# A change to a kernel

A Trainium2 kernel in raw Bass. Each change is traced through the code before it is run; then its result is given, and at the end why.

## The inputs

From the reference program:

~~~python
D_MODEL = 1024
BATCH = 1
SEQ = 256
DEPTH = 1
ATT_Q_HEADS = 8
ATT_KV_HEADS = 2
ATT_HEAD_DIM = 64
WINDOW = 128
ATT_BLOCK = 128
GLA_HEADS = 4
GLA_DK = 64
GLA_DV = 128
GLA_GATE_RANK = 16
GLA_GATE_NORMALIZER = 16.0
GLA_CHUNK = 64
N_EXPERTS = 32
TOP_K = 4
D_EXPERT = 1024
SWIGLU_LIMIT = 7.0
SWIGLU_ALPHA = 1.702
MOE_BLOCK = 128
NORM_EPS = 1e-6
ATT_WIDTH = ATT_Q_HEADS * ATT_HEAD_DIM
ATT_KV_WIDTH = ATT_KV_HEADS * ATT_HEAD_DIM
GLA_K_WIDTH = GLA_HEADS * GLA_DK
GLA_V_WIDTH = GLA_HEADS * GLA_DV
MIX_WIDTH = ATT_WIDTH + GLA_V_WIDTH
IN_SPLITS = (ATT_WIDTH, ATT_KV_WIDTH, ATT_KV_WIDTH, GLA_K_WIDTH, GLA_K_WIDTH, GLA_V_WIDTH, GLA_V_WIDTH, GLA_GATE_RANK)
IN_WIDTH = 2 * ATT_WIDTH + 2 * ATT_KV_WIDTH + 2 * GLA_K_WIDTH + 2 * GLA_V_WIDTH + GLA_GATE_RANK - ATT_WIDTH
HEAD_DIM = 64
NSA_HEADS = 4
NSA_W = NSA_HEADS * HEAD_DIM
NSA_CMP_LEN = 32
NSA_CMP_STRIDE = 16
NSA_CMP_HIDDEN = 256
NSA_SEL_BLOCK = 64
NSA_TOPN = 16
NSA_WINDOW = 512
MOBA_HEADS = 4
BIG = 1e9
def setup_inputs(seed=0):
    out = dict(first_inputs(seed))
    for name, value in second_inputs(seed + 1).items():
        if name != "x":
            out[name + "_2"] = value
    for name, value in third_inputs(seed + 2).items():
        if name != "x":
            out[name + "_3"] = value
    return out
def setup_inputs(seed=0):
    import zlib
    import numpy as np
    out = dict(_drawn_inputs(seed))
    spreads = {}
    factors = {'g_post_mix': 2.821,
     'g_post_ffn': 5.619,
     'sinks': 3.042,
     'b_mlp1': 4.62,
     'b_mlp2': 5.574,
     'c_3': 8.0,
     'w_ada_3': 8.0,
     'b_ada_3': 8.0,
     'norm1_3': 8.0,
     'norm2_3': 8.0,
     'w_in_3': 8.0,
     'w_ret_o_3': 8.0,
     'q_norm_3': 8.0,
     'kv_norm_3': 8.0,
     'w_uq_3': 8.0,
     'w_ukv_3': 8.0,
     'w_mla_o_3': 8.0,
     'w_out_3': 8.0,
     'w_grp_3': 8.0,
     'b_grp_3': 64.0,
     'w_exp_3': 8.0,
     'b_exp_3': 64.0,
     'w1_3': 8.0,
     'w3_3': 8.0,
     'w2_3': 8.0,
     'final_norm_3': 7.933}
    for name, (base, spread) in spreads.items():
        noise = np.random.default_rng([zlib.crc32(name.encode()), seed]).standard_normal(out[name].shape)
        drawn = base * np.exp(spread * noise) if base else spread * noise
        out[name] = __import__('jax').numpy.asarray(drawn.astype(out[name].dtype))
    for name, factor in factors.items():
        out[name] = (out[name] * factor).astype(out[name].dtype)
    return out
~~~

## The kernel

This version passes the check below. Parts that the changes do not touch are left out, as marked.

~~~python
from contextlib import ExitStack
import numpy as np
import concourse.bass as bass
from concourse import mybir
F32 = mybir.dt.float32
ALU = mybir.AluOpType
ACT = mybir.ActivationFunctionType
AX = mybir.AxisListType
P = 128
S = 256
NT = S // P
D = 1024
KT = D // P
E1, F1 = 32, 1024
# ... lines 15 to 20 left out
SLOTS = 3
SLAB = 4096
BANK = 512
# ... lines 24 to 26 left out
C1 = 32
STRIPS1 = 4
PASSES = E1 + TOP1 * S // C1
C3 = 32
JOBS = 4
QUADS = E3 // JOBS
# ... lines 33 to 36 left out
THROUGH, OF_PASS = 1, 1 + E1
END1 = OF_PASS + PASSES + 2
# ... lines 39 to 41 left out
WORK_COLUMNS = QUAD_OF + PASSES3 + 2
NIOTA = 96
BLK, PART = 16, 4
NBLK, NPART = S // BLK, BLK // PART
# ... lines 46 to 57 left out
    first, end, first_slab, release, product, slab = {}, {}, {}, [], 0, 0
# ... lines 59 to 65 left out
        end[name] = product
# ... lines 67 to 105 left out
GVSLOTS = 3
# ... lines 107 to 113 left out
def build(nc, I, out, rel_scratch):
    first, end, first_slab, release = product_plan()
    landed = landed_plan()
    with ExitStack() as ctx:
        def sb(name, shape):
            return ctx.enter_context(nc.sbuf_tensor(name, shape, F32))
        def sem(name):
            return ctx.enter_context(nc.semaphore(name))
        ring = sb("ring", [P, SLOTS, SLAB])
        X = sb("X", [P, NT, D])
        H = sb("H", [P, NT, D])
        HTY = sb("HTY", [P, SLAB])
# ... lines 126 to 134 stand in the diff
        decay = BIAS[:, 0:4, :]
        ropes = BIAS[:, 4:8, :]
        ident = sb("ident", [P, P])
        window = sb("window", [P, S])
        causal = sb("causal", [P, S])
        diag, same = sb("diag", [P, P]), sb("same", [P, P // BLK])
        heads2 = sb("heads2", [P, 2])
        ones = sb("ones", [P, S])
        tri = sb("tri", [P, P])
        work = ctx.enter_context(nc.sbuf_tensor("work", [P, WORK_COLUMNS], mybir.dt.int32))
# ... lines 145 to 149 left out
        stat = sb("stat", [P, 256])
        scr = sb("scr", [P, 13312])
        ps = ctx.enter_context(nc.psum_tensor("ps", [P, 8, BANK], F32))
        def shaped(v, shape):
            names = "abcd"[:len(shape)]
            if len(shape) == 1:
                return v
            return v.rearrange(f"p ({' '.join(names)}) -> p {' '.join(names)}",
                               **{k: s for k, s in zip(names, shape)})
        def carve(base, *shape):
# ... lines 160 to 165 stand in the diff
        conv_g, conv_b, hgrn_g = rows[:, 1024:1280], rows[:, 1280:1536], rows[:, 1536:1792]
        iota = rows[:, 1792:1792 + NIOTA]
        cvec = shaped(cols[:, 0:16], (2, KT))
        b_gate = cols[:, 16:18]
        conv_bias = cols[:, 18:20]
        tab = cols[0:33, 24:32]
        cmp_pe = shaped(cols[:, 32:64], (2, 16))
        csil = shaped(cols[:, 64:80], (2, KT))
# ... lines 174 to 179 left out
        onehot = Y[0:33, 1, BANK:2 * BANK]
        slab_landed = [sem(f"slab_landed{i}") for i in range(SLOTS)]
        product_ready, product_free = sem("product_ready"), sem("product_free")
# ... lines 183 to 189 stand in the diff
        x_landed, stored = sem("x_landed"), sem("stored")
        dve_step, act_step = sem("dve_step"), sem("act_step")
        var_ready, std_ready = sem("var_ready"), sem("std_ready")
        cond_ready, h1_ready, loglog_ready = (sem(n) for n in ("cond_ready", "h1_ready", "loglog_ready"))
        mix_ready, h2_ready, route_shift, route_exp, gates_ready = (sem(n) for n in (
# ... lines 195 to 205 stand in the diff
        m3_landed = [sem(f"m3_landed{i}") for i in range(6)]
        x1_ready, blocks_ready, conv_gated, conv_ready, convln_ready, keep_ready, log_ready = (sem(n) for n in (
            "x1_ready", "blocks_ready", "conv_gated", "conv_ready", "convln_ready", "keep_ready", "log_ready"))
        y2_ready, relu_ready, x2_ready, u1_ready, cq_ready, rope_ready = (sem(n) for n in (
            "y2_ready", "relu_ready", "x2_ready", "u1_ready", "cq_ready", "rope_ready"))
        ret_scores, ret_decayed, ret_out, ret_copied, ret_ready, mlarope_ready = (sem(n) for n in (
            "ret_scores", "ret_decayed", "ret_out", "ret_copied", "ret_ready", "mlarope_ready"))
        ret_gated, merge_ready, u2_ready, final_ready, mla_ready, convsilu_ready = (sem(n) for n in (
            "ret_gated", "merge_ready", "u2_ready", "final_ready", "mla_ready", "convsilu_ready"))
        att = {n: sem("att_" + n) for n in (
            "scores", "scores_read", "shift", "probs", "turned", "turned_copied", "out", "out_read", "sink")}
        lin = {n: sem("lin_" + n) for n in (
# ... lines 218 to 221 left out
        ada_bias = [scr[0:6 * D // P, col:col + P] for col in (6144, 5120)]
        ada_quarters = carve(6272, P), carve(5248, P)
        Q1, AV = carve(0, 4, S), carve(1024, NT, P)
# ... lines 225 to 244 stand in the diff
        LQ = carve(6400, 2, NBLK, BLK)
        GLA_AT = carve(12032, 4, S), carve(4608, 4, P)
        GLA_LD, HG_LD = carve(10496, 2, PART, S), carve(5376, 2, PART, S)
        flat_h = H.rearrange("p a d -> p (a d)")
        QS, LQS = shaped(flat_h[:, 0:768], (2, 3, 2, NBLK * PART)), shaped(flat_h[:, 768:1152], (2, 3, NBLK, PART))
        OFFS = shaped(flat_h[:, 1152:1280], (4, P // BLK, PART))
        KS = shaped(HTY[:, 0:1536], (3, 2, S))
# ... lines 252 to 344 left out
        def _(sp):
            at = [0]
            def slab():
                s = at[0]
                at[0] += 1
                if s >= SLOTS:
                    sp.wait_ge(product_ready, release[s - SLOTS])
                return s
            def load(s, dst, src):
                sp.dma_start(dst, src).then_inc(slab_landed[s % SLOTS], 16)
# ... lines 355 to 358 left out
            with nc.allow_non_contiguous_dma("short vectors"):
                for dst, src in ((cvec[:, 0, :], I["c"][0].rearrange("(p k) -> p k", k=KT)),
                                 (cvec[:, 1, :], I["c_3"][0].rearrange("(p k) -> p k", k=KT)),
                                 (ada_bias[0], I["b_ada"][0].rearrange("(n c) -> n c", c=P)), (ident[:, :], I["c_ident"])):
                    sp.dma_start(dst, src).then_inc(first_landed, 16)
            sp.dma_start(X[:, :, :], I["x"][0].rearrange("(a p) n -> p a n", p=P)).then_inc(x_landed, 16)
            def ada_view(ap):
                return ap.rearrange("(p k) n -> p k n", k=KT)
            wide = list(range(0, 6 * D + 1, BANK))
            column_slabs(I["w_ada"][0], wide[:5], ada_view)
# ... lines 369 to 394 stand in the diff
            for kv in range(2):
                s = slab()
                load(s, slot(s, 16, S), kpn(I["nsa_cmp_w1_2"][0, kv]))
# ... lines 398 to 412 left out
            for grp in range(2):
# ... lines 414 to 416 left out
                for half in range(2):
                    dst = shaped(ring[:, s % SLOTS, 2304:3072], (3, 4, 64))[:, :, :, 32 * half:32 * half + 32]
# ... lines 419 to 430 left out
            def expert_slab(e, j):
                if j < 4:
                    sp.dma_start(m3_slabs[j][:, 0], pkn(w1[e + j])).then_inc(m3_landed[j], 16)
                    sp.dma_start(m3_slabs[j][:, 1], pkn(w3e[e + j])).then_inc(m3_landed[j], 16)
                else:
                    sp.dma_start(m3_slabs[j].rearrange("p (e k) n -> p e k n", e=2), w2[bass.ds(e + 2 * (j - 4), 2)].rearrange("e (p k) n -> p e k n", p=P))\
                        .then_inc(m3_landed[j], 16)
            sp.wait_ge(product_ready, end["out3"])
            for j in range(3):
                expert_slab(0, j)
            sp.wait_ge(u2_ready, NT)
            expert_slab(0, 3)
            sp.wait_ge(product_ready, end["route3"])
            expert_slab(0, 4)
            expert_slab(0, 5)
            sp.wait_ge(m3["counted"], 1)
            with sp.Fori(1, QUADS) as q:
                through = sp.value_load(work[0:1, bass.ds(q + (THROUGH3 - 1), 1)], min_val=1, max_val=PASSES3)
                sp.wait_ge(m3["up"], through)
                for j in range(4):
                    expert_slab(4 * q, j)
                sp.wait_ge(m3["down"], through)
                for j in (4, 5):
                    expert_slab(4 * q, j)
            sp.wait_ge(final_ready, 1)
            sp.dma_start(out[0].rearrange("(a p) n -> p a n", p=P), H[:, :, :]).then_inc(stored, 16)
            sp.wait_ge(stored, 16)
        @block.gpsimd
        def _(pool):
            n = [0]
            def const(dst, src):
                n[0] += 1
                pool.dma_start(dst, src).then_inc(consts_landed, 16)
            def row(ap):
                return ap.partition_broadcast(P)
            def vector(v):
                if v >= GVSLOTS:
                    pool.wait_ge(vec_used, v - GVSLOTS + 1)
                name = VECTORS[v]
                src = I[name] if name == "final_norm_3" else I[name][0]
                pool.dma_start(GV[:, v % GVSLOTS, :], row(src)).then_inc(vec_landed[v % GVSLOTS], 16)
# ... lines 472 to 503 left out
            for i, (area, value) in enumerate(((tab[32:33, :], 1.0), (ones[:, :], 1.0), (BD[:, :, :, :], 0.0),
                                               (QD[:, :, :, :, :], 0.0), (KC[:, :, :], 0.0))):
                pool.memset(area, value).then_inc(zeros_ready, 1)
                pool.wait_ge(zeros_ready, i + 1)
            pool.wait_ge(rel_stored, 16)
            rs = rel_scratch
            pool.dma_start(BIASR, bass.AP(rs.tensor, 0, [[1, P], [BANK, 8], [1, S]])).then_inc(rel_landed, 16)
            with nc.allow_non_contiguous_dma("every sixteenth distance"):
                for t in range(NT):
                    for h in range(4):
# ... lines 514 to 538 stand in the diff
            pool.dma_start(convrow, I["conv_dw_w_2"][0]).then_inc(block2_params_landed, 16)
# ... lines 540 to 547 stand in the diff
            for v in range(8, 11):
                vector(v)
        @block.tensor
        def _(pe):
# ... lines 552 to 556 left out
            def close(mm):
                mm.then_inc(product_ready, 1)
# ... lines 559 to 565 left out
            def turn(src, ready=None):
# ... lines 567 to 688 left out
            def linear_attention(n, KDb, LDb, AT, v, dv):
# ... lines 690 to 705 left out
                for i in range(NBLK):
                    pe.wait_ge(lin["keys"], NBLK * n + i + 1)
# ... lines 708 to 730 left out
            pe.wait_ge(zeros_ready, 5)
# ... lines 732 to 773 left out
            pe.wait_ge(mix_ready, 1)
            turn(Y)
            pe.wait_ge(product_free, end["mix1T"])
            wide_by_tile("out1")
# ... lines 778 to 791 left out
            def start_sums():
# ... lines 793 to 795 left out
                mm.then_inc(m1["gates_turned"], 1)
                pe.wait_ge(m1["gates_read"], 1)
# ... lines 798 to 802 left out
            def gather(n):
                pe.wait_ge(m1["pick"], n + 1)
                if not (isinstance(n, int) and n == 0):
                    pe.wait_ge(m1["gather_read"], n)
                for a in range(NT):
                    for q in range(STRIPS1):
                        mm = pe.matmul(ps[C1 * q:C1 * (q + 1), 3, 0:S], PICK[:, a, :], H[:, a, S * q:S * (q + 1)],
                                       start=a == 0, stop=a == NT - 1)
                mm.then_inc(m1["gather"], 1)
            def turn_tokens(n):
                pe.wait_ge(m1["slots_read"], n + 1)
                for i in range(2):
                    mm = pe.transpose(ps[:, 3, P * i:P * (i + 1)], XS[:, i:S:2], ident[:, :])
                mm.then_inc(m1["turn_tokens"], 1)
            def back(n):
                pe.wait_ge(m1["pick_back"], n + 1)
                for a in range(NT):
# ... lines 820 to 862 stand in the diff
                    for half in range(2):
                        r = slice(2 * C1 * half, 2 * C1 * (half + 1))
                        mm = pe.matmul(sum_bank(a, half), GPT[r, P * a:P * (a + 1)], YS[r, :], start=False, stop=last,
                                       skip_group_check=True)
# ... lines 867 to 899 stand in the diff
            turn(X)
            b = bank()
            for c in range(2):
# ... lines 903 to 907 left out
            w = slot(s, KT, BANK)
# ... lines 909 to 973 left out
            pe.wait_ge(mix_ready, 2)
# ... lines 975 to 1087 left out
            def gather(n):
                pe.wait_ge(m3["pick"], n + 1)
                if not (isinstance(n, int) and n <= 1):
                    pe.wait_ge(m3["down_read"], n - 1)
                for half in range(2):
                    for k in range(4):
                        mm = mm_k(ps[:, 2 + half, P * k:P * (k + 1)], lambda a: H[:, a, 4 * half + k:D:KT],
                                  lambda a: PICK3[:, a, :], NT)
                    mm.then_inc(m3["gather"], 1)
            def up(n, q):
                pe.wait_ge(m3["gather_read"], 2 * n + 2)
                for j in range(4):
                    pe.wait_ge(m3_landed[j], 32 * q + 32)
                for k in range(KT):
                    for t in range(JOBS):
                        mm = pe.matmul(ps[32 * t:32 * (t + 1), 0, :].rearrange("p (x f) -> p x f", x=2),
                                       XG3[:, k, C3 * t:C3 * (t + 1)], m3_slabs[t][:, :, k, :], start=k == 0, stop=k == KT - 1)
                mm.then_inc(m3["up"], 1)
            def scatter(n, last=False):
                pe.wait_ge(m3["back_read"], n + 1)
                pe.wait_ge(m3["down_read"], n + 1)
                for a in range(NT):
                    for half in range(2):
                        mm = pe.matmul(sum_bank(a, half), PT3[:, P * a:P * (a + 1)], YS3[:, BANK * half:BANK * (half + 1)],
                                       start=False, stop=last, skip_group_check=True)
                if last:
                    mm.then_inc(m3["sum"], 1)
            def turn_hidden(n):
                pe.wait_ge(m3["hidden"], n + 1)
                for c in range(2):
                    mm = pe.transpose(ps[:, 1, P * c:P * (c + 1)], aS3[:, c:F3:2], ident[:, :])
                mm.then_inc(m3["turn"], 1)
            def back(n):
                pe.wait_ge(m3["pick_back"], n + 1)
                pe.wait_ge(m3["turn_read"], n + 1)
                for a in range(NT):
                    mm = pe.transpose(ps[:, 1, S + P * a:S + P * (a + 1)], PICKG3[:, a, :], ident[:, :])
                mm.then_inc(m3["back"], 1)
            def down(n, q):
# ... lines 1127 to 1147 left out
            n_passes = pe.value_load(work[0:1, COUNT3:COUNT3 + 1], min_val=QUADS, max_val=PASSES3)
# ... lines 1149 to 1152 left out
        def _(act):
# ... lines 1154 to 1156 left out
            def step(ins):
                ins.then_inc(act_step, 1)
                steps[0] += 1
                act.wait_ge(act_step, steps[0])
# ... lines 1161 to 1165 left out
            def read(dst, src, func=ACT.Copy, **kw):
                act.activation(dst, src, func, **kw).then_inc(product_free, 1)
# ... lines 1168 to 1228 left out
            def linear_attention(n, cum, KDb, dst, dv):
                act.wait_ge(lin["queries"], n + 1)
                for i in range(1, NBLK):
                    if i >= 2:
                        act.wait_ge(lin["keys_used"], NBLK * n + i - 1)
# ... lines 1234 to 1238 left out
                for a in range(NT):
                    act.activation(dst[:, a, :], ps[:, 4 + a, 0:4 * dv], ACT.Copy).then_inc(lin["read"], 1)
            def log_sigmoid_part(dst, src):
                step(act.activation(dst, src, ACT.Abs))
                step(act.activation(dst, dst, ACT.Exp, scale=-1.0))
                act.activation(dst, dst, ACT.Ln, bias=1.0).then_inc(loglog_ready, 1)
# ... lines 1245 to 1289 left out
            act.activation(LX[:, :, :], LX[:, :, :], ACT.Exp).then_inc(route_exp, 1)
            read(MASKED[:, :], product()[:, 0:3 * E1])
            def slots(n):
                act.wait_ge(m1["gather"], n + 1)
                act.activation(XS, ps[:, 3, 0:S], ACT.Copy).then_inc(m1["slots_read"], 1)
            def gathered(n):
                if not (isinstance(n, int) and n == 0):
                    act.wait_ge(m1["up"], n)
                act.wait_ge(m1["turn_tokens"], n + 1)
                act.activation(XG.rearrange("p (q i) c -> p i q c", i=2), ps[:, 3, 0:S].rearrange("p (i q c) -> p i q c", i=2, q=STRIPS1),
                               ACT.Copy).then_inc(m1["gather_read"], 1)
            def way_back(n):
                act.wait_ge(m1["back"], n + 1)
                act.activation(GPT, ps[:, 2, S:2 * S], ACT.Copy).then_inc(m1["back_read"], 1)
            def gate(n):
                act.wait_ge(m1["glu"], n + 1)
                act.activation(sig, glu, ACT.Sigmoid, scale=1.702).then_inc(m1["sig"], 1)
            def turned_hidden(n):
                act.wait_ge(m1["turn"], n + 1)
# ... lines 1309 to 1337 stand in the diff
                    .then_inc(m1["sum_read"], 1)
            root(2)
            turned()
# ... lines 1341 to 1346 stand in the diff
            b = two(product(), 76)
            act.activation(GN[:, :, :], b[:, :, 64:76], ACT.Sigmoid)
            read(VW[:, :, :], b[:, :, 0:64])
            read(QM[:, :, :], two(product()))
# ... lines 1351 to 1408 left out
            for h in range(4):
                act.wait_ge(ret_out, h + 1)
                act.activation(Y[:, :, S * h:S * (h + 1)], two(ps[:, 6 + h % 2, :]), ACT.Copy).then_inc(ret_copied, 1)
# ... lines 1412 to 1438 left out
            def gathered(n):
                for half in range(2):
                    act.wait_ge(m3["gather"], 2 * n + half + 1)
                    act.activation(XG3[:, 4 * half:4 * half + 4, :], ps[:, 2 + half, :].rearrange("p (k c) -> p k c", k=4),
                                   ACT.Copy).then_inc(m3["gather_read"], 1)
            def gate(n):
                act.wait_ge(m3["up"], n + 1)
                act.activation(sil3, ps[:, 0, 0:F3], ACT.Silu).then_inc(m3["sil"], 1)
            def turned_hidden(n):
                act.wait_ge(m3["turn"], n + 1)
                act.activation(hT3[:, :, :], two(ps[:, 1, :], P), ACT.Copy).then_inc(m3["turn_read"], 1)
            def way_back(n):
                act.wait_ge(m3["back"], n + 1)
                act.activation(PT3, ps[:, 1, S:2 * S], ACT.Copy).then_inc(m3["back_read"], 1)
            def outputs(n):
                act.wait_ge(m3["down"], n + 1)
                act.activation(YS3.rearrange("p (c n) -> p c n", c=2), ps[:, 2:4, :], ACT.Copy).then_inc(m3["down_read"], 1)
# ... lines 1456 to 1463 left out
            act.wait_ge(m3["listed"], 1)
            n_passes = act.value_load(work[0:1, COUNT3:COUNT3 + 1], min_val=QUADS, max_val=PASSES3)
# ... lines 1466 to 1473 left out
        def _(dve):
# ... lines 1475 to 1477 left out
            def step(ins):
                ins.then_inc(dve_step, 1)
                steps[0] += 1
                dve.wait_ge(dve_step, steps[0])
            def tell(ins, signal, value):
                ins.then_inc(signal, 1)
                dve.wait_ge(signal, value)
            def vector(ahead=0):
                v = vectors[0] + ahead
                dve.wait_ge(vec_landed[v % GVSLOTS], 16 * (v // GVSLOTS + 1))
                return GV[:, v % GVSLOTS, :]
# ... lines 1489 to 1580 left out
            def finish(u):
# ... lines 1582 to 1595 left out
                dst = Y[:, t, at:at + 4 * width].rearrange("p (h d) -> p h d", h=4)
# ... lines 1597 to 1660 left out
            def linear_attention(n, q, k, LQb, KDb, AT):
# ... lines 1662 to 1674 left out
                dve.sem_inc(lin["keys"], 1)
                for i in range(1, NBLK):
                    dve.wait_ge(lin["kexp"], (NBLK - 1) * n + i)
                    kd = KDb[:, i % 2, :, 0:BLK * i]
                    dve.tensor_tensor(kd, kd, k[:, :, 0:BLK * i], ALU.mult).then_inc(lin["keys"], 1)
                dve.wait_ge(lin["keys_used"], NBLK * (n + 1))
# ... lines 1681 to 1720 left out
            dve.wait_ge(zeros_ready, 5)
# ... lines 1722 to 1737 left out
            for a in range(NT):
                dve.wait_ge(product_free, end["out1"] - 2 * (NT - 1 - a))
# ... lines 1740 to 1742 left out
            dve.wait_ge(product_free, end["route1"])
# ... lines 1744 to 1766 left out
            step(dve.tensor_scalar(EPLACE, EPLACE, -far, None, ALU.add))
            step(dve.tensor_copy(rcur.unsqueeze(2), EPLACE[:, :, 0:1]))
            picked(0)
            through = WORK[:, THROUGH:THROUGH + E1]
            shape = [P, E1, S // C1]
            step(dve.tensor_scalar(ESTEPS, iota[:, 0:S // C1], float(C1), None, ALU.mult))
            step(dve.tensor_tensor(EMORE, count.unsqueeze(2).to_broadcast(shape), ESTEPS.unsqueeze(1).to_broadcast(shape), ALU.is_gt))
            step(dve.tensor_reduce(EPASS, EMORE, AX.X, ALU.add))
            step(dve.tensor_scalar(EPASS, EPASS, 1.0, None, ALU.max))
# ... lines 1776 to 1788 stand in the diff
            step(dve.reciprocal(moment[:, 2:2 + NT], moment[:, 0:NT]))
            tell(dve.tensor_tensor(GT[:, :, :], GT[:, :, :], moment[:, 2:2 + NT].unsqueeze(2).to_broadcast([P, NT, E1]),
                                   ALU.mult), gates_ready, 1)
            step(dve.tensor_copy(gcur.unsqueeze(2), GT[:, :, 0:1]))
            def activation(n, astep):
                dve.wait_ge(m1["up"], n + 1)
                tell(dve.tensor_scalar(glu, ps[:, 0, 0:BANK:2], 7.0, None, ALU.min), m1["glu"], n + 1)
                tell(dve.tensor_scalar(lin1, ps[:, 0, 1:BANK:2], 7.0, -7.0, ALU.min, ALU.max), m1["up_read"], n + 1)
# ... lines 1797 to 1806 stand in the diff
            def expert_pass(n):
                own = [0]
                def astep(ins):
# ... lines 1810 to 1812 left out
                dve.wait_ge(m1["gather"], n + 1)
                if not (isinstance(n, int) and n == 0):
                    dve.wait_ge(m1["back"], n)
# ... lines 1816 to 1820 left out
            n_passes = dve.value_load(work[0:1, 0:1], min_val=E1, max_val=PASSES)
# ... lines 1822 to 1825 left out
            dve.sem_inc(x1_ready, 1)
# ... lines 1827 to 1880 left out
            add_layer_norm(H, (end["out2"] - 2, end["out2"]), lambda a: dve.sem_inc(y2_ready, 1))
# ... lines 1882 to 1939 left out
            dve.sem_inc(mla_ready, 1)
# ... lines 1941 to 2002 left out
            tell(dve.tensor_copy(work[:, COUNT3:QUAD_OF], WORK3[:, 0:1 + QUADS]), m3["counted"], 1)
            number = iota[:, 0:PASSES3 + 2]
            shape = [P, PASSES3 + 2, QUADS]
            ended = through3.unsqueeze(1).to_broadcast(shape)
# ... lines 2007 to 2009 left out
            tell(dve.tensor_copy(work[:, QUAD_OF:], WORK3[:, 1 + QUADS:]), m3["listed"], 1)
# ... lines 2011 to 2024 left out
            def quad_of(n):
                return dve.value_load(work[0:1, n + QUAD_OF:n + QUAD_OF + 1] if isinstance(n, int) else work[0:1, bass.ds(n + QUAD_OF, 1)],
                                      min_val=0, max_val=QUADS - 1)
# ... lines 2028 to 2036 left out
                tell(dve.tensor_tensor(aS3, ps[:, 0, F3:2 * F3], sil3, ALU.mult), m3["hidden"], n + 1)
# ... lines 2038 to 2043 left out
            n_passes = dve.value_load(work[0:1, COUNT3:COUNT3 + 1], min_val=QUADS, max_val=PASSES3)
# ... lines 2045 to 2073 left out
~~~

## The check

Each version is built for the chip and then run in the instruction-level simulator with its race detector on. The run must end, and the outputs must be finite and agree with the reference within bounds. A version can fail by a data race, a semaphore race, a deadlock, NaN or inf, wrong values, a read of memory that it has not written, or a refusal by the build. The simulator fills memory that was never written with NaN and refuses most reads of bytes that still belong to an earlier tile.

## Change 1, to the kernel above

~~~diff
--- before.py
+++ after.py
@@ -126,9 +126,10 @@
         HT = HTY[:, 0:KT * S].rearrange("p (k s) -> p k s", k=KT)
         Y = HTY[:, KT * S:].rearrange("p (a d) -> p a d", a=NT)
         MOD = sb("MOD", [P, 6, D])
-        GV = sb("GV", [P, GVSLOTS, D])
-        BD = sb("BD", [P, 4, 2, S])
-        QD = sb("QD", [P, 2, NBLK, 2, BLK])
+        spare = sb("spare", [P, GVSLOTS * D + 12 * S])
+        GV = spare[:, 0:GVSLOTS * D].rearrange("p (v d) -> p v d", v=GVSLOTS)
+        BD = spare[:, GVSLOTS * D:GVSLOTS * D + 8 * S].rearrange("p (g h s) -> p g h s", g=4, h=2)
+        QD = spare[:, GVSLOTS * D + 8 * S:].rearrange("p (c b h i) -> p c b h i", c=2, b=NBLK, h=2)
         KC = sb("KC", [P, 2, NCMP])
         BIAS = sb("BIAS", [P, 8, S])
         BIASC = sb("BIASC", [P, NT, 4, NCMP])
@@ -160,6 +161,10 @@
             n = int(np.prod(shape))
             assert base + n <= 13312, (base, shape)
             return shaped(scr[:, base:base + n], shape)
+        def borrow(base, *shape):
+            n = int(np.prod(shape))
+            assert D <= base and base + n <= GVSLOTS * D + 12 * S, (base, shape)
+            return shaped(spare[:, base:base + n], shape)
         b_router, b_route3 = rows[:, 0:32], rows[:, 32:68]
         qn_row, kvn_row = rows[:, 128:512], rows[:, 512:768]
         gla_norm, sinks = rows[:, 768:896], rows[:, 896:904]
@@ -183,7 +188,7 @@
         consts_landed, first_landed = sem("consts_landed"), sem("first_landed")
         vec_landed = [sem(f"vec_landed{i}") for i in range(GVSLOTS)]
         vec_used = sem("vec_used")
-        zeros_ready = sem("zeros_ready")
+        zeros_ready, zeros_again = sem("zeros_ready"), sem("zeros_again")
         rel_stored, rel_landed = sem("rel_stored"), sem("rel_landed")
         moe1_params_landed = sem("moe1_params_landed")
         block2_params_landed, tables_landed = sem("block2_params"), sem("tables")
@@ -195,11 +200,13 @@
             "mix_ready", "h2_ready", "route_shift", "route_exp", "gates_ready"))
         m1 = {n: sem("m1_" + n) for n in (
             "counted", "listed", "masked", "pick", "pick_back", "gather", "slots_read", "turn_tokens", "gather_read", "back", "back_read",
-            "up", "up_read", "glu", "sig", "hidden", "turn", "turn_read", "gates_turned", "gates_read", "down_begun", "down", "down_read",
+            "up", "up_read", "glu", "sig", "hidden", "turn", "turn_read", "gates_turned", "gates_read", "down_read",
             "scatter", "sum", "sum_read", "step")}
-        m1_slab_used = [sem(f"m1_slab_used{j}") for j in range(3)]
+        m1_slab_used = [sem(f"m1_slab_used{j}") for j in range(6)]
+        m1_moved, m1_moving = [sem(f"m1_moved{j}") for j in range(2)], sem("m1_moving")
         m1_landed = [sem(f"m1_landed{i}") for i in range(6)]
         m1_row_landed = sem("m1_row_landed")
+        m1_first_landed = [sem(f"m1_first_landed{j}") for j in range(2)]
         m3 = {n: sem("m3_" + n) for n in (
             "counted", "listed", "masked", "pick", "pick_back", "gather", "gather_read", "up", "sil", "hidden", "turn",
             "turn_read", "down", "down_read", "back", "back_read", "sum", "sum_read", "step")}
@@ -225,20 +232,21 @@
         GQ, GK = carve(1280, 2, S), carve(1792, 2, S)
         GVV, GG = carve(2304, NT, BANK), carve(3328, NT, BANK)
         GA, GZ, GL, CUM = carve(4352, S), carve(4608, 2, S), carve(5120, 2, S), carve(5632, 2, S)
-        b1row = scr[:, 0:BANK]
-        XG, XS, GPT = carve(512, KT, C1), carve(768, S), carve(1024, S)
-        PICK, PICKG = carve(1280, NT, C1), carve(1344, NT, STRIPS1, C1)
-        glu, lin1, sig, aS = carve(1600, S), carve(1856, S), carve(2112, S), carve(2368, S)
-        aT, YS = carve(2624, 2, P), carve(2880, BANK)
-        GT, EPLACE, MASK = carve(5248, NT, E1), carve(5312, NT, E1), carve(5376, NT, E1)
-        MASKED, LX = carve(5440, 3 * E1), carve(5536, NT, E1)
-        LOGITS1, CHOSEN1, TOPL = carve(5600, NT, 4 + E1), carve(5672, NT, 4 + E1), carve(5744, NT, 8)
-        rcur, gcur = carve(5760, NT), carve(5762, NT)
-        EPASS, ESTEPS, EMORE = carve(5764, E1), carve(5796, S // C1), carve(3392, E1, S // C1)
-        OFFSET1, START1, PASSED1 = carve(3648, PASSES + 2), carve(3714, PASSES + 2), carve(7084, PASSES + 2, E1)
-        WORK = carve(3780, END1)
-        gatesT = scr[0:E1, 5804:6060]
-        b2row = scr[0:E1, 6060:7084]
+        XG, XS, GPT = carve(0, KT, C1), carve(256, S), carve(512, S)
+        aT = carve(768, 2, P)
+        m1_arrivals = [carve(1024 + SLAB * j, 2, 2 * F1) for j in range(2)]
+        b1row, YS = borrow(1024, BANK), borrow(1536, BANK)
+        glu, lin1, sig, aS = borrow(2048, S), borrow(2304, S), borrow(2560, S), borrow(2816, S)
+        PASSED1, EMORE = borrow(1536, PASSES // 2 + 1, E1), borrow(1536, E1, S // C1)
+        PICK, PICKG = borrow(3072, NT, C1), borrow(3136, NT, STRIPS1, C1)
+        GT, EPLACE, MASK = borrow(3392, NT, E1), borrow(3456, NT, E1), borrow(3520, NT, E1)
+        MASKED, LX = borrow(3584, 3 * E1), borrow(3680, NT, E1)
+        LOGITS1, CHOSEN1, TOPL = borrow(3744, NT, 4 + E1), borrow(3816, NT, 4 + E1), borrow(3888, NT, 8)
+        rcur, gcur = borrow(3904, NT), borrow(3906, NT)
+        EPASS, ESTEPS, START1 = borrow(3908, E1), borrow(3940, S // C1), borrow(3948, E1)
+        OFFSET1, WORK = borrow(3980, PASSES + 2), borrow(4046, END1)
+        gatesT = spare[0:E1, 4160:4416]
+        b2row = spare[0:E1, 4416:5440]
         m1_slabs = [shaped(ring[:, j, :], (2, 2 * F1)) for j in range(3)] + [
             MOD[:, 1:5, :].rearrange("p (k m) d -> p k (m d)", k=2), shaped(HTY[:, :], (4, D)), carve(9216, 4, D)]
         GLA_KD = carve(10496, 2, 2, S)
@@ -369,26 +377,48 @@
             column_slabs(I["w_in"][0], [0, 512, 1024, 1536, 2048, 2320])
             column_slabs(I["w_ada"][0], wide[4:], ada_view)
             column_slabs(I["w_out"][0], [0, 512, 1024])
-            def expert_slab(e, j):
-                sp.dma_start(m1_slabs[j], I["w_mlp1"][0][e][2 * P * j:2 * P * (j + 1), :].rearrange("(p k) n -> p k n", p=P)).then_inc(m1_landed[j], 16)
+            def expert_slab(e, j, dst=None):
+                if j < 4:
+                    src = I["w_mlp1"][0][e][2 * P * j:2 * P * (j + 1), :].rearrange("(p k) n -> p k n", p=P)
+                    sp.dma_start(m1_slabs[j] if dst is None else dst, src).then_inc(m1_landed[j], 16)
+                else:
+                    sp.dma_start(m1_slabs[j].rearrange("p (t k) n -> p t k n", t=2),
+                                 I["w_mlp2"][0][e][BANK * (j - 4):BANK * (j - 3), :].rearrange("(t p k) n -> p t k n", t=2, p=P))\
+                        .then_inc(m1_landed[j], 16)
             def expert_row(e):
                 sp.dma_start(b1row[0:P:32, :], I["b_mlp1"][0][bass.ds(e, 1), :].rearrange("e (c n) -> (e c) n", c=4))\
                     .then_inc(m1_row_landed, 16)
+            def next_expert(e, begin):
+                through = sp.value_load(work[0:1, bass.ds(e + (THROUGH - 1), 1)], min_val=1, max_val=PASSES)
+                for j in (2, 3):
+                    sp.wait_ge(m1_slab_used[j], through)
+                    expert_slab(e, j)
+                sp.wait_ge(m1["up"], through)
+                expert_row(e)
+                for j in (4, 5):
+                    sp.wait_ge(m1_slab_used[j], through)
+                    expert_slab(e, j)
+                if begin:
+                    for j in range(2):
+                        sp.wait_ge(m1_moved[j], e + 1)
+                        expert_slab(e + 1, j, m1_arrivals[j])
+            sp.wait_ge(mix_ready, 1)
+            expert_slab(0, 5)
+            for j in range(2):
+                expert_slab(1, j, m1_arrivals[j])
             sp.wait_ge(product_ready, end["out1"])
-            for j in range(3):
-                expert_slab(0, j)
+            for j in range(2):
+                sp.dma_start(m1_slabs[j], I["w_mlp1"][0][0][2 * P * j:2 * P * (j + 1), :].rearrange("(p k) n -> p k n", p=P)).then_inc(m1_first_landed[j], 16)
+            expert_slab(0, 2)
             sp.wait_ge(h2_ready, NT)
             expert_slab(0, 3)
             expert_row(0)
+            sp.wait_ge(product_ready, end["route1"])
+            expert_slab(0, 4)
             sp.wait_ge(m1["counted"], 1)
-            with sp.Fori(1, E1) as e:
-                through = sp.value_load(work[0:1, bass.ds(e + (THROUGH - 1), 1)], min_val=1, max_val=PASSES)
-                for j in range(3):
-                    sp.wait_ge(m1_slab_used[j], through)
-                    expert_slab(e, j)
-                sp.wait_ge(m1["up"], through)
-                expert_slab(e, 3)
-                expert_row(e)
+            with sp.Fori(1, E1 - 1) as e:
+                next_expert(e, True)
+            next_expert(E1 - 1, False)
             n_passes = sp.value_load(work[0:1, 0:1], min_val=E1, max_val=PASSES)
             sp.wait_ge(m1["up"], n_passes)
             column_slabs(I["w_in_2"][0], [0, 512, 908, 1420, 1932, 2444, 2956])
@@ -514,25 +544,19 @@
                         pool.dma_start(BIASCR[:, t, h, :], bass.AP(rs.tensor, 159 - P * t + BANK * h, [[1, P], [16, NCMP]]))\
                             .then_inc(rel_landed, 16)
             vector(3)
-            def expert_slab(e, j):
-                pool.dma_start(m1_slabs[j].rearrange("p (t k) n -> p t k n", t=2),
-                               I["w_mlp2"][0][e][BANK * (j - 4):BANK * (j - 3), :].rearrange("(t p k) n -> p t k n", t=2, p=P))\
-                    .then_inc(m1_landed[j], 16)
-            pool.wait_ge(mix_ready, 1)
-            expert_slab(0, 5)
             pool.wait_ge(h2_ready, NT)
             pool.dma_start(b2row, I["b_mlp2"][0]).then_inc(moe1_params_landed, 16)
-            vector(4)
-            vector(5)
-            pool.wait_ge(product_ready, end["route1"])
-            expert_slab(0, 4)
+            for j in range(2):
+                pool.wait_ge(m1_first_landed[j], 16)
+                pool.sem_inc(m1_moved[j], 1)
             pool.wait_ge(m1["counted"], 1)
             with pool.Fori(1, E1) as e:
                 through = pool.value_load(work[0:1, bass.ds(e + (THROUGH - 1), 1)], min_val=1, max_val=PASSES)
-                pool.wait_ge(m1["down_begun"], through)
-                expert_slab(e, 4)
-                pool.wait_ge(m1["down"], through)
-                expert_slab(e, 5)
+                for j in range(2):
+                    pool.wait_ge(m1_landed[j], 16 * e)
+                    pool.wait_ge(m1_slab_used[j], through)
+                    pool.sem_inc(m1_moving, 1)
+                    pool.tensor_copy(m1_slabs[j], m1_arrivals[j]).then_inc(m1_moved[j], 1)
             pool.wait_ge(m1["sum"], 1)
             pool.dma_start(cw2, I["nsa_cmp_w2_2"][0].rearrange("a (c p) n -> p a c n", p=P)).then_inc(block2_params_landed, 16)
             pool.dma_start(pww, kpn(I["conv_pw_w_2"][0])).then_inc(block2_params_landed, 16)
@@ -540,8 +564,10 @@
             for kv in range(2):
                 pool.dma_start(cmp_b1[kv], I["nsa_cmp_b1_2"][0][kv:kv + 1, :]).then_inc(block2_params_landed, 16)
             pool.dma_start(ada_bias[1], I["b_ada_3"][0].rearrange("(n c) -> n c", c=P)).then_inc(block2_params_landed, 16)
-            vector(6)
-            vector(7)
+            for area in (BD, QD):
+                pool.memset(area, 0.0).then_inc(zeros_again, 1)
+            for v in range(4, 8):
+                vector(v)
             pool.wait_ge(mix_ready, 2)
             pool.dma_start(decay, I["c_decay"].rearrange("p (h s) -> p h s", h=4)).then_inc(tables_landed, 16)
             pool.dma_start(ropes, I["c_ropes"].rearrange("p (h s) -> p h s", h=4)).then_inc(tables_landed, 16)
@@ -820,43 +846,44 @@
                     mm = pe.transpose(ps[:, 2, S + P * a:S + P * (a + 1)], PICKG[:, a, :, :].rearrange("p t c -> p (t c)"),
                                       ident[:, :])
                 mm.then_inc(m1["back"], 1)
-            def up(n, b, e):
-                if b == 0 and not (isinstance(n, int) and n == 0):
+            def up(n, e):
+                if not (isinstance(n, int) and n == 0):
                     pe.wait_ge(m1["up_read"], n)
-                for j in (2 * b, 2 * b + 1):
-                    if j == 3:
-                        pe.wait_ge(m1_row_landed, 16 * e + 16)
-                    pe.wait_ge(m1_landed[j], 16 * e + 16)
+                for j in range(4):
+                    if j < 2:
+                        pe.wait_ge(m1_moved[j], e + 1)
+                    else:
+                        if j == 3:
+                            pe.wait_ge(m1_row_landed, 16 * e + 16)
+                        pe.wait_ge(m1_landed[j], 16 * e + 16)
                     for i in range(2):
                         for c in range(STRIPS1):
                             mm = pe.matmul(ps[C1 * c:C1 * (c + 1), 0, :], XG[:, 2 * j + i, :],
                                            m1_slabs[j][:, i, BANK * c:BANK * (c + 1)], start=j + i == 0, stop=False)
-                    if j < 3:
-                        mm.then_inc(m1_slab_used[j], 1)
-                if b == 1:
-                    for c in range(STRIPS1):
-                        mm = pe.matmul(ps[C1 * c:C1 * (c + 1), 0, :], ones[32 * c:32 * c + 1, 0:C1], b1row[32 * c:32 * c + 1, :],
-                                       start=False, stop=True)
-                    mm.then_inc(m1["up"], 1)
+                    mm.then_inc(m1_slab_used[j], 1)
+                for c in range(STRIPS1):
+                    mm = pe.matmul(ps[C1 * c:C1 * (c + 1), 0, :], ones[32 * c:32 * c + 1, 0:C1], b1row[32 * c:32 * c + 1, :],
+                                   start=False, stop=True)
+                mm.then_inc(m1["up"], 1)
             def turn_hidden(n):
                 pe.wait_ge(m1["hidden"], n + 1)
                 pe.wait_ge(m1["back_read"], n + 1)
                 for i in range(2):
                     mm = pe.transpose(ps[:, 2, P * i:P * (i + 1)], aS[:, i:S:2], ident[:, :])
                 mm.then_inc(m1["turn"], 1)
-            def down(n, e):
-                pe.wait_ge(m1["turn_read"], n + 1)
-                for j in (4, 5):
-                    pe.wait_ge(m1_landed[j], 16 * e + 16)
-                    for i in range(2):
-                        for t in range(2):
-                            c = 2 * (j - 4) + t
-                            for half in range(2):
-                                r = 2 * C1 * half + C1 * t
-                                mm = pe.matmul(ps[r:r + C1, 1, :], aT[:, i, C1 * c:C1 * (c + 1)],
-                                               m1_slabs[j][:, 2 * t + i, BANK * half:BANK * (half + 1)],
-                                               start=j + i == 4, stop=j + i == 6)
-                    mm.then_inc(m1["down_begun" if j == 4 else "down"], 1)
+            def down(n, e, j):
+                if j == 4:
+                    pe.wait_ge(m1["turn_read"], n + 1)
+                pe.wait_ge(m1_landed[j], 16 * e + 16)
+                for i in range(2):
+                    for t in range(2):
+                        c = 2 * (j - 4) + t
+                        for half in range(2):
+                            r = 2 * C1 * half + C1 * t
+                            mm = pe.matmul(ps[r:r + C1, 1, :], aT[:, i, C1 * c:C1 * (c + 1)],
+                                           m1_slabs[j][:, 2 * t + i, BANK * half:BANK * (half + 1)],
+                                           start=j + i == 4, stop=j + i == 6)
+                mm.then_inc(m1_slab_used[j], 1)
             def scatter(n, last=False):
                 pe.wait_ge(m1["down_read"], n + 1)
                 for a in range(NT):
@@ -867,33 +894,28 @@
                 mm.then_inc(m1["sum" if last else "scatter"], 1)
             def expert_of(n):
                 return pe.value_load(work[0:1, bass.ds(n + OF_PASS, 1)], min_val=0, max_val=E1 - 1)
-            def expert_pass(n, e, e_before):
+            def expert_pass(n, e):
                 pe.wait_ge(m1["gather_read"], n + 1)
-                up(n, 0, e)
-                turn_hidden(n - 1)
+                up(n, e)
+                if isinstance(n, int):
+                    start_sums()
+                else:
+                    scatter(n - 1)
+                back(n)
+                turn_hidden(n)
                 gather(n + 1)
-                down(n - 1, e_before)
+                down(n, e, 4)
                 turn_tokens(n + 1)
-                up(n, 1, e)
-                scatter(n - 1)
-                back(n)
+                down(n, e, 5)
             pe.sem_inc(m1["scatter"], 1)
             pe.wait_ge(product_free, end["rank1"])
             gather(0)
             turn_tokens(0)
-            pe.wait_ge(m1["gather_read"], 1)
-            up(0, 0, 0)
-            up(0, 1, 0)
-            start_sums()
-            gather(1)
-            turn_tokens(1)
-            back(0)
+            expert_pass(0, 0)
             pe.wait_ge(m1["listed"], 1)
             n_passes = pe.value_load(work[0:1, 0:1], min_val=E1, max_val=PASSES)
             with pe.Fori(1, n_passes) as n:
-                expert_pass(n, expert_of(n), expert_of(n - 1))
-            turn_hidden(n_passes - 1)
-            down(n_passes - 1, expert_of(n_passes - 1))
+                expert_pass(n, expert_of(n))
             scatter(n_passes - 1, last=True)
             pe.wait_ge(x1_ready, 1)
             pe.wait_ge(block2_params_landed, 96)
@@ -1309,29 +1331,27 @@
                 act.activation(aT, two(ps[:, 2, :], P), ACT.Copy).then_inc(m1["turn_read"], 1)
             def outputs(n):
                 act.wait_ge(m1["scatter"], n + 1)
-                act.wait_ge(m1["down"], n + 1)
+                act.wait_ge(m1_slab_used[5], n + 1)
                 act.activation(YS, ps[:, 1, :], ACT.Copy).then_inc(m1["down_read"], 1)
             def expert_pass(n):
-                turned_hidden(n - 1)
+                gate(n)
+                if isinstance(n, int):
+                    gates_back()
+                way_back(n)
+                turned_hidden(n)
                 slots(n + 1)
-                outputs(n - 1)
                 gathered(n + 1)
-                gate(n)
-                way_back(n)
+                outputs(n)
+            def gates_back():
+                act.wait_ge(m1["gates_turned"], 1)
+                act.activation(gatesT, ps[0:E1, 7, 0:S], ACT.Copy).then_inc(m1["gates_read"], 1)
             slots(0)
             gathered(0)
-            gate(0)
-            act.wait_ge(m1["gates_turned"], 1)
-            act.activation(gatesT, ps[0:E1, 7, 0:S], ACT.Copy).then_inc(m1["gates_read"], 1)
-            slots(1)
-            gathered(1)
-            way_back(0)
+            expert_pass(0)
             act.wait_ge(m1["listed"], 1)
             n_passes = act.value_load(work[0:1, 0:1], min_val=E1, max_val=PASSES)
             with act.Fori(1, n_passes) as n:
                 expert_pass(n)
-            turned_hidden(n_passes - 1)
-            outputs(n_passes - 1)
             act.wait_ge(m1["sum"], 1)
             for a in range(NT):
                 act.activation(Y[:, a, :].rearrange("p (c n) -> p c n", c=2), ps[:, 4 + 2 * a:6 + 2 * a, :], ACT.Copy)\
@@ -1341,6 +1361,7 @@
             read(convw[:, :, 0:CONVW], two(product(), 32)[:, :, 0:CONVW])
             read(Q2[:, :, :], two(product()))
             read(KCT[:, :, :], two(product()))
+            act.wait_ge(zeros_again, 2)
             diagonal(product(), 0, 1)
             read(VS[:, :, :], two(product(), 64))
             diagonal(product(), 1, 1)
@@ -1776,13 +1797,16 @@
             step(dve.tensor_tensor_scan(through, ones[:, 0:E1], EPASS, 0.0, ALU.mult, ALU.add))
             step(dve.tensor_copy(WORK[:, 0:1], through[:, E1 - 1:]))
             tell(dve.tensor_copy(work[:, 0:OF_PASS], WORK[:, 0:OF_PASS]), m1["counted"], 1)
-            number = iota[:, 0:PASSES + 2]
-            shape = [P, PASSES + 2, E1]
+            half = PASSES // 2 + 1
+            shape = [P, half, E1]
             ended = through.unsqueeze(1).to_broadcast(shape)
-            step(dve.tensor_tensor(PASSED1, ended, number.unsqueeze(2).to_broadcast(shape), ALU.is_le))
-            step(dve.tensor_reduce(WORK[:, OF_PASS:], PASSED1, AX.X, ALU.add))
-            step(dve.tensor_scalar(WORK[:, OF_PASS:], WORK[:, OF_PASS:], E1 - 1.0, None, ALU.min))
-            tell(dve.tensor_copy(work[:, OF_PASS:END1], WORK[:, OF_PASS:]), m1["listed"], 1)
+            listed = WORK[:, OF_PASS:]
+            for i in range(2):
+                number = iota[:, half * i:half * (i + 1)].unsqueeze(2).to_broadcast(shape)
+                step(dve.tensor_tensor(PASSED1, ended, number, ALU.is_le))
+                step(dve.tensor_reduce(listed[:, half * i:half * (i + 1)], PASSED1, AX.X, ALU.add))
+            step(dve.tensor_scalar(listed, listed, E1 - 1.0, None, ALU.min))
+            tell(dve.tensor_copy(work[:, OF_PASS:END1], listed), m1["listed"], 1)
             dve.wait_ge(route_exp, 1)
             step(dve.tensor_tensor(GT[:, :, :], MASK[:, :, :], LX[:, :, :], ALU.mult))
             step(dve.tensor_reduce(moment[:, 0:NT], GT[:, :, :], AX.X, ALU.add))
@@ -1797,10 +1821,9 @@
                 dve.wait_ge(m1["sig"], n + 1)
                 astep(dve.tensor_tensor(sig, sig, glu, ALU.mult))
                 tell(dve.scalar_tensor_tensor(aS, lin1, 1.0, sig, ALU.add, ALU.mult), m1["hidden"], n + 1)
-            step(dve.tensor_tensor(PASSED1, PASSED1, ended, ALU.mult))
-            step(dve.tensor_reduce(START1, PASSED1, AX.X, ALU.max))
-            step(dve.tensor_tensor(OFFSET1, number, START1, ALU.subtract))
-            step(dve.tensor_scalar(OFFSET1, OFFSET1, float(C1), None, ALU.mult))
+            step(dve.tensor_tensor(START1, through, EPASS, ALU.subtract))
+            step(dve.scalar_tensor_tensor(EPLACE, START1.unsqueeze(1).to_broadcast([P, NT, E1]), float(C1), EPLACE, ALU.mult, ALU.add))
+            step(dve.tensor_scalar(OFFSET1, iota[:, 0:PASSES + 2], float(C1), None, ALU.mult))
             def expert_of(n):
                 return dve.value_load(work[0:1, n + OF_PASS:n + OF_PASS + 1] if isinstance(n, int) else work[0:1, bass.ds(n + OF_PASS, 1)],
                                       min_val=0, max_val=E1 - 1)
~~~

### Trace

1. The hunks, in order.
- GV, BD and QD become views of one `spare` tensor, and `borrow` carves it from column 1024 up.
- The semaphores `zeros_again`, `m1_moved`, `m1_moving` and `m1_first_landed` are added, `m1_slab_used` grows to 6, and `down_begun` and `down` go.
- The MoE1 scratch moves to new columns. `m1_arrivals` takes scr 1024..9216.
- SP takes over slabs 4 and 5 and loads experts' slabs 0 and 1 into the arrivals.
- Pool copies the arrivals into ring slots 0 and 1, later rezeroes BD and QD, and loads vectors 4 to 7 afterwards.
- PE and ACT lose the one-pass skew, and ACT gains a `zeros_again` wait.
- DVE lists passes in two halves and folds each expert's start into EPLACE.

2. Sizes. GV is 3*1024 = 3072 columns, BD 4*2*256 = 2048 and QD 2*16*2*16 = 1024. The sum 6144 equals `GVSLOTS * D + 12 * S`, so SBUF does not grow. With TOP_K = 4, PASSES is 32 + 4*256/32 = 64 and END1 is 33 + 66 = 99.

3. Do borrowed areas overlap while live? PICK 3072..3136, PICKG ..3392, GT ..3456, EPLACE ..3520, MASK ..3584, MASKED ..3680, LX ..3744, LOGITS1 ..3816, CHOSEN1 ..3888, TOPL ..3904, rcur and gcur ..3908, EPASS ..3940, ESTEPS ..3948, START1 ..3980, OFFSET1 ..4046, WORK ..4145, gatesT 4160..4416, b2row 4416..5440. These are disjoint. PASSED1 is 33*32 = 1056 columns, 1536..2592, over YS, glu, lin1 and 32 columns of sig. Its last reader is the second `tensor_reduce`, a `step`. DVE writes glu and lin1 later, ACT writes sig after `m1["glu"]`, and YS follows `m1_slab_used[5]`, which descends from `hidden`. The overlap is ordered.

4. What of the old contents of GV? b1row is loaded after `sp.wait_ge(h2_ready, NT)`, and b2row after `pool.wait_ge(h2_ready, NT)`. Vectors 4 and 5 would hit slots 1 and 2, and they are now issued only after `pool.wait_ge(m1["sum"], 1)`.

5. scr: XG 0..256, XS ..512, GPT ..768, aT ..1024, arrivals 1024..5120 and 5120..9216, slab 5 from 9216 to 13312. No overlap. The first arrivals land after `sp.wait_ge(mix_ready, 1)`. Earlier tenants include q/k/v, GLA data and the ada scratch at 6144..6400. The attention and GLA data feed the mix. The lines that read the ada scratch are left out, so this order cannot be traced to a line.

6. Arrival counts. `m1_landed[0]` reaches 16 with expert 1. Pool trip e=1 waits 16*1 and `m1_slab_used[0] >= through[0]`, then its copy raises `m1_moved[0]` from 1 to 2. SP trip e=1 waits `m1_moved >= 2` and loads expert 2, giving 32. A middle trip e=16 waits landed 256, raises moved to 17, and SP then loads expert 17. SP's Fori ends at e=30 and loads expert 31; Pool e=31 waits 496 and raises moved to 32. PE `up(n, 31)` waits `e + 1` = 32. The separate `next_expert(E1 - 1, False)` loads nothing further. The counts agree.

7. Can one increment stand for another? Expert 0's slabs 0 and 1 use `m1_first_landed`, so for these two slabs the loads of expert 0 and expert 1 do not share a count. The Trainium skill's DMA page warns that two transfers in flight on one semaphore can satisfy a wait early. Here each reload of `m1_landed[j]` follows a wait that needs the previous landing. Both sources of `m1_moved` are Pool instructions, and the bare increment comes first. Nobody waits on `m1_moving`.

8. Slab reuse. Slabs 2 and 3 reload after `m1_slab_used[j] >= through`, b1row after `m1["up"] >= through`, 4 and 5 after the down increments. The bias matmul comes after slab 3's increment but reads only b1row, and `up` guards that. At the end SP waits `m1["up"] >= n_passes` before reusing the ring; PE had waited `m1_moved`, so Pool's copies are finished.

9. Pass 0 for a cycle. PE runs up(0) and start_sums, which waits `gates_read`. ACT is in gate(0), which needs glu(0). DVE needs gather 1 and up 1, both issued already, and its n=0 trip skips the back wait. ACT then reads the gates, PE runs back(0), ACT way_back(0), and turn_hidden(0) has `back_read` 1 and `hidden` 1. gather(1) waits `gather_read` 1, and slots(1), down(0,4), turn_tokens(1), gathered(1), down(0,5) and outputs(0) follow. `m1["scatter"]` is already 1 from `sem_inc`. No cycle appears.

10. Pass 1, a middle pass and the last. scatter(0) waits `down_read` 1 before down(1,4) restarts bank 1. back(1) overwrites half of bank 2 after down(0,4) waited `turn_read` 1. The gather and token transposes in bank 3 alternate through `slots_read` and `gather_read`. At pass 20 outputs wants scatter 21, and scatter(19) has made it 21. The last pass N-1 gathers N as an extra; the final scatter waits `down_read` N, which ACT gives after gathered(N). Hence sum also orders XS and XG.

11. Buffers under the new order. aS(n) is written after up n+1, which follows turn_hidden(n-1). way_back(n) overwrites GPT after back(n), behind scatter(n-1). aT changes after turn(n), behind down(n-1,5). YS changes only after scatter n+1. Each reader precedes its overwrite.

12. DVE listing. half = 33 and two halves give 66, the length of `listed`; iota has 96 columns. START1 = through - EPASS is the first pass of each expert. Old slot base was place - 32*(n - start); the new pair gives place + 32*start - 32*n, the same number. picked(0) and the rcur copy run before the update, but expert 0 starts at 0. An unchosen token at -far stays at or below -far because n >= start. At the extra pass N, the clamp gives expert 31, whose places lie below 32*EPASS, so nothing is picked. The values stay small integers over fp32.

13. Rezeroing. Pool's memsets cover 3072..6144 after sum. PE's reads of PICK, PICKG, gatesT and b2row precede sum. DVE's last `hidden` leads to sum too, though lines 1816-1820, which place the rcur and gcur copies around it, are left out. ACT waits `zeros_again` 2 before the first printed `diagonal`. DVE has no printed wait of its own for QD; the left-out writers would inherit order from later product reads.

14. Operand rules. Pool's copy is fp32 SBUF to SBUF, [P,2,2048] on both sides, with no PSUM. Waiting on a shared port costs time only. The broadcast START1 input and EPLACE are both SBUF from partition 0.

15. Weighing. No printed line shows a fault. The riskiest new access is the pair of arrival loads over scr 1024..9216, which rest on `sp.wait_ge(mix_ready, 1)`; next is the BD and QD memset, closed by `pool.wait_ge(m1["sum"], 1)` and `act.wait_ge(zeros_again, 2)`. If a fault exists, a data race in a left-out line is the likeliest kind. The forecast is that the version passes.

Verdict before the run: it passes the check (chance of passing: 75 in 100).

### Result

The version passed the check.

## Why change 1 passed

A near version failed with a data race:

~~~text
RaceCondition: Single-core race (core 0)
WRITE(spare) without proper synchronization with prior op READ(spare) which is DVE instruction #150, but this WRITE is only synchronized with DVE instructions through #149. The current op is SDMA packets on HWDGE queue of SP (qSPDynamicHW) engines 0,1,2,3 (#27 on engine 0).
Prior Instruction I-6283 : DVE TensorTensor wait:S[vec_landed1]>=16 out=[dt.float32@MOD_set+2048:[[6144, 128], [1, 1024]]] in=[dt.float32@MOD_set+2048:[[6144, 128], [1, 1024]], dt.float32@spare_set+1024:[[6144, 128], [1, 1024]]] op=AluOpType.mult  update:S[vec_used]++1
[cut]
~~~

From that version to this one:

~~~diff
--- before.py
+++ after.py
@@ -204,5 +204,5 @@
             "scatter", "sum", "sum_read", "step")}
         m1_slab_used = [sem(f"m1_slab_used{j}") for j in range(6)]
-        m1_moved = [sem(f"m1_moved{j}") for j in range(2)]
+        m1_moved, m1_moving = [sem(f"m1_moved{j}") for j in range(2)], sem("m1_moving")
         m1_landed = [sem(f"m1_landed{i}") for i in range(6)]
         m1_row_landed = sem("m1_row_landed")
@@ -407,5 +407,4 @@
             for j in range(2):
                 expert_slab(1, j, m1_arrivals[j])
-            expert_row(0)
             sp.wait_ge(product_ready, end["out1"])
             for j in range(2):
@@ -414,4 +413,5 @@
             sp.wait_ge(h2_ready, NT)
             expert_slab(0, 3)
+            expert_row(0)
             sp.wait_ge(product_ready, end["route1"])
             expert_slab(0, 4)
@@ -556,4 +556,5 @@
                     pool.wait_ge(m1_landed[j], 16 * e)
                     pool.wait_ge(m1_slab_used[j], through)
+                    pool.sem_inc(m1_moving, 1)
                     pool.tensor_copy(m1_slabs[j], m1_arrivals[j]).then_inc(m1_moved[j], 1)
             pool.wait_ge(m1["sum"], 1)
~~~

The place that could most easily have broken is `b1row`. It is now `borrow(1024, BANK)`, `spare` columns 1024 to 1536, the first half of GV slot 1 (1024 to 2048). The first `expert_row(0)` therefore overwrites vector 1, which DVE may still be reading if the row is issued too early.

In the near version `expert_row(0)` stood before `sp.wait_ge(product_ready, end["out1"])`, behind `mix_ready`. Its message shows DVE instruction #150 multiplying MOD+2048 by spare+1024 after `vec_landed1>=16`, while the write is ordered only through #149. The writer is an SP transfer on engines 0 to 3. It is the bias row: `b1row` is the only view of `spare` that a printed SP line writes, and `expert_row(0)` is the only SP transfer that the diff moves. The engines agree: `b1row[0:P:32, :]` has four rows, and the Trainium skill's DMA page takes the engine count from the slowest dimension, while a 128-partition slab would use 16.

This version issues the row after `sp.wait_ge(h2_ready, NT)`, which covers that multiply. The line that signals `h2_ready` is left out, but the clean run bears the order out. Later rows wait for `m1["up"]`, and vectors 4 and 5, which would refill slots 1 and 2, now follow `m1["sum"]`.

The rule comes from the message: a DMA write must be synchronized with every earlier DVE read of its bytes. The added `m1_moving` increment has no printed waiter and does not touch this pair. No chip run is shown.

The trace in hindsight. The forecast was right. Step 4 decided it: it cites `sp.wait_ge(h2_ready, NT)` for b1row, but does not name vector 1's reader, and step 15 ranks the arrivals and the memsets as riskiest instead.

Step 6 is false in "loads nothing further": `next_expert(E1 - 1, False)` loads slabs 2, 3, 4 and 5 and the bias row of expert 31, and skips only the arrivals. Step 8 is false in "reads only b1row": the bias matmul also reads `ones`.

Steps 5 and 13 rested on left-out lines: the last readers of the ada scratch, the rcur and gcur copies, and DVE's order on QD. The clean simulator run settles these for the simulator only.

To carry over. When scratch is moved into a buffer whose old contents are still in use, find the last reader of those exact columns and check that the first DMA into them waits for that reader, not for an earlier stage.
